# A change to a kernel

A Trainium2 kernel in Tile. Each change is traced through the code before it is run; then its result is given, and at the end why.

## The inputs

From the reference program:

~~~python
D_MODEL = 2048
BATCH = 1
SEQ = 256
DEPTH = 2
GRID_W = 64
POOL_WINDOWS = (2, 4, 8, 16)
POOL_GROUPS = 4
POOL_GROUP_W = D_MODEL // 16
POOL_W = POOL_GROUPS * POOL_GROUP_W
ATT_HEAD_DIM = 128
ATT_HEADS = (D_MODEL - POOL_W) // ATT_HEAD_DIM
ATT_KV_HEADS = 4
ATT_GROUP = ATT_HEADS // ATT_KV_HEADS
Q_W = ATT_HEADS * ATT_HEAD_DIM
KV_W = ATT_KV_HEADS * ATT_HEAD_DIM
Q_BLOCK = 128
ROPE_THETA = 10000.0
AB_IN_W = POOL_W + Q_W + 2 * KV_W
AB_OUT_W = POOL_W + Q_W
MLSTM_HEADS = 8
MLSTM_HEAD_DIM = D_MODEL // MLSTM_HEADS
MLSTM_W = MLSTM_HEADS * MLSTM_HEAD_DIM
MLSTM_CHUNK = 64
C_IN_W = 4 * MLSTM_W + 4 * MLSTM_HEADS
FORGET_BIAS = 3.0
D_FF = 5632
CONV_WIDTH = 3
NORM_EPS = 1e-6
kernel_name = "hybrid_pool_gqa_mlstm_convffn_encoder"
_drawn_inputs = setup_inputs
def setup_inputs(seed: int = 0) -> dict:
    key = jax.random.key(seed)
    ks = jax.random.split(key, 20)
    n_even = (DEPTH + 1) // 2
    n_odd = DEPTH // 2
    f32 = jnp.float32
    def dense(k, shape, fan_in):
        return jax.random.normal(k, shape, f32) * (fan_in ** -0.5)
    def gain(k, shape):
        return 1.0 + 0.02 * jax.random.normal(k, shape, f32)
    x = jax.random.normal(ks[0], (BATCH, SEQ, D_MODEL), f32)
    norm_mix = gain(ks[1], (DEPTH, D_MODEL))
    norm_ffn = gain(ks[2], (DEPTH, D_MODEL))
    w_in_ab = dense(ks[3], (n_even, D_MODEL, AB_IN_W), D_MODEL)
    pool_w = dense(ks[4], (n_even, POOL_GROUPS, POOL_GROUP_W, POOL_GROUP_W), POOL_GROUP_W)
    pool_scale = gain(ks[5], (n_even, POOL_W))
    q_norm = gain(ks[6], (n_even, ATT_HEAD_DIM))
    k_norm = gain(ks[7], (n_even, ATT_HEAD_DIM))
    w_out_ab = dense(ks[8], (n_even, AB_OUT_W, D_MODEL), AB_OUT_W)
    w_in_c = dense(ks[9], (n_odd, D_MODEL, C_IN_W), D_MODEL)
    gate_base = jnp.array([0.0, FORGET_BIAS, 0.0, FORGET_BIAS], f32)[None, :, None]
    b_gate_c = (gate_base + 0.1 * jax.random.normal(ks[10], (n_odd, 4, MLSTM_HEADS), f32)).reshape(
        n_odd, 4 * MLSTM_HEADS
    )
    h_norm_c = gain(ks[11], (n_odd, MLSTM_W))
    w_out_c = dense(ks[12], (n_odd, MLSTM_W, D_MODEL), MLSTM_W)
    w_up = dense(ks[13], (DEPTH, D_MODEL, 2 * D_FF), D_MODEL)
    conv_w = dense(ks[14], (DEPTH, CONV_WIDTH, 2 * D_FF), CONV_WIDTH)
    conv_b = 0.02 * jax.random.normal(ks[15], (DEPTH, 2 * D_FF), f32)
    w_down = dense(ks[16], (DEPTH, D_FF, D_MODEL), D_FF)
    return {
        "x": x,
        "norm_mix": norm_mix,
        "norm_ffn": norm_ffn,
        "w_in_ab": w_in_ab,
        "pool_w": pool_w,
        "pool_scale": pool_scale,
        "q_norm": q_norm,
        "k_norm": k_norm,
        "w_out_ab": w_out_ab,
        "w_in_c": w_in_c,
        "b_gate_c": b_gate_c,
        "h_norm_c": h_norm_c,
        "w_out_c": w_out_c,
        "w_up": w_up,
        "conv_w": conv_w,
        "conv_b": conv_b,
        "w_down": w_down,
    }
def setup_inputs(seed=0):
    import zlib
    import numpy as np
    out = dict(_drawn_inputs(seed))
    spreads = {}
    factors = {'pool_scale': 4.151,
     'q_norm': 8.0,
     'k_norm': 8.0,
     'h_norm_c': 23.05,
     'norm_ffn': 3.138,
     'conv_b': 3.208}
    for name, (base, spread) in spreads.items():
        noise = np.random.default_rng([zlib.crc32(name.encode()), seed]).standard_normal(out[name].shape)
        drawn = base * np.exp(spread * noise) if base else spread * noise
        out[name] = jnp.asarray(drawn.astype(out[name].dtype))
    for name, factor in factors.items():
        out[name] = (out[name] * factor).astype(out[name].dtype)
    return out
~~~

## The kernel

This version passes the check below. Parts that the changes do not touch are left out, as marked.

~~~python
from contextlib import ExitStack
import numpy as np
import concourse.bass as bass
import concourse.tile as tile
from concourse import mybir
from concourse._compat import with_exitstack
F32 = mybir.dt.float32
F32R = mybir.dt.float32r
AF = mybir.ActivationFunctionType
ALU = mybir.AluOpType
AX = mybir.AxisListType
PSUM = bass.MemoryType.PSUM
P = 128
D = 2048
S = 256
KT = D // P
# ... lines 17 to 19 left out
HD = 128
# ... lines 21 to 26 left out
DFF = 5632
FT = DFF // P
FCH = [4, 8, 8, 8, 8, 8]
CH = 8
NEG = -1.0e30
NGATE = 96 + 8
# ... lines 33 to 40 left out
C_PSC = C_CONV + 2 * 88 * 4
# ... lines 42 to 44 left out
A_COS = A_QN + 512
# ... lines 46 to 48 left out
M_MSK = 0
# ... lines 50 to 71 left out
class Stream:
# ... lines 73 to 85 left out
    def load(self, pieces=1):
# ... lines 87 to 94 left out
        if pair and got[0][0] == got[1][0] == "half" and got[0][1] is got[1][1] and got[0][2] == 0:
            sync.dma_start(self.raw.both(j), got[0][1].rearrange("p (a n) -> p a n", a=2))
        else:
            for k, e in enumerate(got):
                w, kind, src = self.raw.at(j + k), e[0], e[1]
                if kind == "half":
# ... lines 101 to 125 left out
        pin, sync, add = self.tc.keep_in_program_order, self.nc.sync, self.nc.gpsimd
# ... lines 127 to 161 left out
    def split(self, then=None):
# ... lines 163 to 171 left out
        if pair:
            w, hl = self.raw.both(self.w[i][0]), self.hls.both(j)
            self.nc.scalar.copy(hl[:, :, 0], w)
            self.nc.vector.tensor_sub(hl[:, :, 1], w, hl[:, :, 0].bitcast(F32))
        else:
            w, hl = self.raw.at(self.w[i][0]), self.hls.at(j)
            for c in range(0, width, n):
                (self.nc.vector.tensor_copy if i + c == 0 else self.nc.scalar.copy)(
# ... lines 180 to 211 left out
    def add(self, gen, delay=0.0):
# ... lines 213 to 242 left out
def trunk(ctx: ExitStack, tc: tile.TileContext, gx, xT, xn, call, catt, cml, weights, make, out):
# ... lines 244 to 253 left out
    sm1 = pool("small1", 1)
# ... lines 255 to 283 left out
    def rsqrt(ss, n, scale, name):
        t = smp.tile([P, n], F32, tag=f"rv{n}", name=f"rv_{name}")
        v.tensor_scalar(t, ss, scale, EPS, ALU.mult, ALU.add)
# ... lines 287 to 291 left out
        v.tensor_scalar(e, e, -0.5, 1.5, ALU.mult, ALU.add)
# ... lines 293 to 298 left out
    wps = psp.tile([P, 512], F32, tag="ps", name="wps")
    wact = smp.tile([P, 8], F32, tag="qss", name="wact")
    a.activation(wact, mhalf, AF.Copy)
    for i in range(WARM):
        pe.matmul(wps[:, :256], warm[:, :P], warm, start=True, stop=True, skip_group_check=True)
    class Norm:
        def __init__(self, n):
# ... lines 306 to 308 left out
            self.blocks, self.R, self.rcol = 0, None, None
# ... lines 310 to 315 left out
        def block(self, b):
            for k in (4 * b, 4 * b + 2):
                tr = psp.tile([P, 2, S], F32, tag="ps", name=f"xt{self.n}_{k}")
                for j in range(2):
                    for t in range(2):
                        c = (k + j) * P
                        pe.transpose(tr[:, j, t * P : t * P + P], x[:, t, c : c + P], ident)
                for j in range(2):
                    self.parts(k + j, tr[:, j])
# ... lines 325 to 330 left out
        def high(self, j, src, gn):
            a.activation(self.xx[:, j, 0, :], src, AF.Copy, scale=gn)
        def low(self, j, src, gn):
            v.scalar_tensor_tensor(
                self.xx[:, j, 1, :], src, gn,
                self.xx[:, j, 0, :].bitcast(F32), ALU.mult, ALU.subtract)
        def squares(self, b):
            for t in range(2):
                sq = sm1.tile([P, 512], F32, tag="sq", name=f"sq{self.n}_{b}{t}")
                a.activation(sq, x[:, t, b * 512 : b * 512 + 512], AF.Square, accum_out=self.ss[:, t, b : b + 1])
        def finish(self):
# ... lines 342 to 347 left out
            if n % 2 == 0:
                rr = dram.tile([2, P], F32, tag="rr", name=f"rr{n}")
                g.dma_start(rr.rearrange("t p -> p t"), self.rcol)
                R = sm1.tile([P, S], F32, tag="R", name=f"R{n}")
                g.dma_start(R.rearrange("p (t q) -> p t q", t=2), rr.unsqueeze(0).to_broadcast([P, 2, P]))
                self.R = R
                return
            dg = sm1.tile([P, 2 * P + 16], F32, tag="dg", name=f"dg{n}")[:, : 2 * P]
# ... lines 356 to 359 left out
            pr = psp.tile([P, 512], F32, tag="ps", name=f"npr{n}")
            mm(pr[:, 0:S], ones, dg.rearrange("p a b -> p (a b)"), True, True)
            R = sm1.tile([P, S], F32, tag="R", name=f"R{n}")
            v.tensor_copy(R, pr[:, 0:S])
            self.R = R
    def stat_group(act, kts, name):
        ps = mmp.tile([P, 2, 2, S], F32, tag="mm", name=name)
# ... lines 367 to 398 left out
        ps = mmp.tile([P, 2, 512 if width > 256 else width], F32, tag="mm", name=name)
# ... lines 400 to 417 left out
    def gather(tp, ps, name):
        tb = tp.tile([P, 2, S], F32, tag="tb", name=f"tb_{name}")
        a.copy(tb, ps[:, :, 1, :])
        v.tensor_add(tb, ps[:, :, 0, :], tb)
        return tb
    def bc(ap, n):
        return ap.unsqueeze(1).to_broadcast([ap.shape[0], n, ap.shape[1]])
    def residual(ps, b, eng=None):
# ... lines 426 to 428 left out
    def out_proj(cat, norm, name, parts, ready):
        pss = [mmp.tile([P, 2, 512], F32, tag="mm", name=f"op{name}_{i}") for i in range(2)]
# ... lines 431 to 434 left out
        for b in range(NB):
            if b >= 2:
                ps = mmp.tile([P, 2, 512], F32, tag="mm", name=f"op{name}_{b}")
# ... lines 438 to 441 left out
            norm.add(b)
    def attention_layer(norm, nxt):
        with ExitStack() as es:
            def lp(name, bufs):
                return es.enter_context(tc.tile_pool(name=name, bufs=bufs, reuse_waits="tile"))
            kp, tp, t1p = lp("att_c", 1), lp("att_t", 2), lp("att_1", 1)
# ... lines 448 to 451 left out
            def block(ps, ti, dst, name):
                rot = tp.tile([P, 2, 512], F32, tag="rot", name=f"rot_{name}")
                ss = smp.tile([P, 8], F32, tag="qss", name=f"qss_{name}")
                sq = sm1.tile([P, 512], F32, tag="sq", name=f"hsq_{name}")[:, :P]
                for t in range(2):
                    for h in range(4):
                        a.activation(sq, ps[:, t, h * P : h * P + P], AF.Square,
                                     accum_out=ss[:, 4 * t + h : 4 * t + h + 1])
                for t in range(2):
# ... lines 461 to 467 left out
                    v.tensor_mul(rot[:, t, :].rearrange("p (h d) -> p h d", h=4),
                                 ps[:, t, :].rearrange("p (h d) -> p h d", h=4), bc(tab[:, ti, t], 4))
                    v.tensor_add(rot[:, t, :], rot[:, t, :], t2)
                yield 9.5
                def scales():
                    s3 = ss.rearrange("p (t h) -> p t h", t=2)
                    rc = norm.rcol.unsqueeze(2).to_broadcast([P, 2, 4])
                    for _ in range(2):
# ... lines 476 to 481 left out
                if name == "k":
                    yield from wv.wait(lambda: norm.blocks == NB)
                    fin = norm.finish()
# ... lines 485 to 491 left out
                for h2 in range(2):
                    if name != "k":
                        yield from wv.take("qt")
                    tr = psp.tile([P, 2, S], F32, tag="ps", name=f"tr_{name}{h2}")
                    for h in range(2):
                        for t in range(2):
                            c = (2 * h2 + h) * P
                            pe.transpose(tr[:, h, t * P : t * P + P], rot[:, t, c : c + P], ident)
                    d = dst(h2)
                    a.copy(d[:, 0], tr)
                    v.tensor_sub(d[:, 1], tr, d[:, 0].bitcast(F32))
# ... lines 503 to 508 left out
            def head(h, qt, hh, kt, vt, rq):
                yield from wv.take("pr")
                kv = h // GROUP
                sc = psp.tile([P, 2, S], F32, tag="ps", name=f"sc{h}")
# ... lines 513 to 521 left out
                v.scalar_tensor_tensor(mx, mx, -1.0, sl, ALU.mult, ALU.mult)
                pr = tp.tile([P, 2, S], F32, tag="pr", name=f"pr{h}")
                sm = smp.tile([P, 2], F32, tag="sm", name=f"sm{h}")
                for t in range(2):
                    a.activation(pr[:, t, :], sc[:, t, :], AF.Exp, bias=mx[:, t : t + 1], scale=sl[:, t : t + 1],
                                 accum_out=sm[:, t : t + 1])
                v.reciprocal(sm, sm)
                for t in range(2):
                    a.activation(pr[:, t, :], pr[:, t, :], AF.Copy, scale=sm[:, t : t + 1])
# ... lines 531 to 535 left out
                tr = psp.tile([P, 2, S], F32, tag="ps", name=f"ptr{h}")
                for s_ in range(2):
                    for t in range(2):
                        pe.transpose(tr[:, s_, t * P : t * P + P], pr[:, t, s_ * P : s_ * P + P], ident)
                pt = tp.tile([P, 2, 2, S], F32R, tag="pt", name=f"pt{h}")
                a.copy(pt[:, 0], tr)
                v.tensor_sub(pt[:, 1], tr, pt[:, 0].bitcast(F32))
# ... lines 543 to 545 left out
                ov = psp.tile([P, 2, S], F32, tag="ps", name=f"ov{h}")
                for s_ in range(2):
                    v_h = vt[:, 0, s_, kv * P : kv * P + P]
                    v_l = vt[:, 1, s_, kv * P : kv * P + P]
                    mm(ov[:, 0, :], v_h, pt[:, 0, s_, :], s_ == 0, False)
                    mm(ov[:, 0, :], v_h, pt[:, 1, s_, :], False, False)
                    mm(ov[:, 0, :], v_l, pt[:, 0, s_, :], False, s_ == 1)
                c = cat(4 + h)
                a.copy(c[:, 0, :], ov[:, 0, :])
                v.tensor_sub(c[:, 1, :], ov[:, 0, :], c[:, 0, :].bitcast(F32))
                done.add(h)
            def xx(k):
                return norm.xx[:, k]
            def ahead(k):
                if k + 3 < KT:
                    norm.parts(k + 2, a_x[:, k + 2])
                    norm.parts(k + 3, a_x[:, k + 3])
            def x_in(b):
                nc.sync.dma_start(x[:, :, b * 512 : b * 512 + 512], xn[:, :, b * 512 : b * 512 + 512])
            def squares(k):
                if k < 4:
                    x_in(k // 2 + 2)
                if 2 <= k < 10:
                    norm.squares(k // 2 - 1)
                if k == 8:
                    norm.blocks = NB
                if k == 10:
                    nc.sync.dma_start(cst[:, C_CONV:], call[:, C_CONV:])
            def tables(k):
# ... lines 575 to 579 left out
                if k == 14:
                    for i in range(4):
                        gn = kc[:, A_QN + i * P : A_QN + (i + 1) * P]
                        tr = kc[:, A_COS + (i % 2) * 2 * P : A_COS + (i % 2 + 1) * 2 * P]
                        v.tensor_mul(tab[:, i], tr.rearrange("p (t d) -> p t d", t=2), bc(gn, 2))
# ... lines 585 to 589 left out
            def q_block(ps, qb, gap):
                yield from wv.wait(lambda: qb == 0 or f"q{qb - 1}" in done)
                qt = []
                def dst(i):
                    qt.append(tp.tile([P, 2, 2, S], F32R, tag="qt", name=f"qt{qb}{i}"))
# ... lines 595 to 602 left out
            def pool_group(ps, g2):
                if g2 == 0:
                    pw = tp.tile([P, 4, P], F32, tag="rot", name="pw")
                    a.dma_start(pw.rearrange("p g d -> p (g d)"), catt[:, A_PW : A_PW + 512])
                    inv = tp.tile([P, 4, S], F32, tag="rot", name="inv")
# ... lines 608 to 610 left out
                u = gather(tp, ps, f"pool{g2}")
                v.tensor_mul(u, u, bc(norm.R, 2))
                yield 0.6
                pad = tp.tile([P, 2, S + 16], F32, tag="q0", name=f"pad{g2}")
                for j in range(2):
# ... lines 616 to 623 left out
                    while n < w:
                        nx = t1p.tile([P, S + 16], F32, tag=(f"w{j}", f"qt2{j}")[n.bit_length() % 2],
                                      name=f"w{gi}_{n}")
# ... lines 627 to 634 left out
                py = psp.tile([P, 2, S], F32, tag="ps", name=f"py{g2}")
                for j in range(2):
                    mm(py[:, j, :], pw[:, 2 * g2 + j, :], pad[:, j, :S], True, True)
                for j in range(2):
                    c = cat(2 * g2 + j)
                    scale = cst[:, C_PSC + 2 * g2 + j : C_PSC + 2 * g2 + j + 1]
                    a.activation(c[:, 0, :], py[:, j, :], AF.Copy, scale=scale)
                    v.scalar_tensor_tensor(c[:, 1, :], py[:, j, :], scale, c[:, 0, :].bitcast(F32),
                                           ALU.mult, ALU.subtract)
                done.add(f"pool{g2}")
            kc = tp.tile([P, A_PW], F32, tag="rot", name="katt")
            g.tensor_copy(gcol, gx0[:, :NG])
            srcs = [(j, gx0[:, NG + j * S : NG + j * S + S], gx0[:, j : j + 1]) for j in range(2)]
            norm.high(*srcs[0])
            def then(j):
                norm.low(*srcs[j])
                if j == 0:
                    norm.high(*srcs[1])
# ... lines 653 to 664 left out
            vf = tp.tile([P, 2, 512], F32, tag="rot", name="vf")
            for t in range(2):
                a.activation(vf[:, t, :], ps[:, t, :], AF.Copy, scale=norm.rcol[:, t : t + 1])
            a.copy(vt[:, 0], vf)
# ... lines 669 to 682 left out
    def mlstm_layer(norm, nxt):
        with ExitStack() as es:
            def lp(name, bufs):
                return es.enter_context(tc.tile_pool(name=name, bufs=bufs, reuse_waits="tile"))
            kp, tp, t1p = lp("ml_c", 1), lp("ml_t", 2), lp("ml_1", 1)
# ... lines 688 to 692 left out
            def xx(k):
                return norm.at(k)
# ... lines 695 to 697 left out
            def gates(ps):
                gn = t1p.tile([P, 2, P], F32, tag="arg", name="gn")
                g.memset(gn, 0.0)
                for t in range(2):
                    a.activation(gn[:, t].rearrange("p (c h) -> p c h", c=4)[:, :, :MH],
                                 ps[:, t, MD : MD + 32].rearrange("p (c h) -> p c h", c=4),
                                 AF.Copy, scale=norm.rcol[:, t : t + 1])
                yield 3.0
                tr = psp.tile([P, S], F32, tag="ps", name="gtr")[:NGATE]
                for t in range(2):
                    pe.transpose(tr[:, t * P : t * P + P], gn[:, t, :NGATE], ident)
                pre = kp.tile([NGATE, S], F32, tag="pre", name="pre")
                v.tensor_scalar_add(pre, tr, kc[:NGATE, M_BG : M_BG + 1])
                ra = t1p.tile([40, 4, S], F32, tag="og", name="rows_a")
                rb = t1p.tile([40, 4, S], F32, tag="at", name="rows_b")
                la, le, ll, B, gg, M, E, on = (r[:, j, :] for r in (ra, rb) for j in range(4))
                f = gg
                a.copy(f, pre[64:104, :])
                a.activation(la, f, AF.Abs)
                a.activation(le, la, AF.Exp, scale=-1.0)
                a.activation(le, le, AF.Ln, bias=1.0)
# ... lines 719 to 722 left out
                v.tensor_tensor_scan(B[0:8], on[0:8], ll[0:8], 0.0, ALU.mult, ALU.add)
                v.tensor_tensor_scan(B[32:40, ::-1], on[32:40], ll[32:40, ::-1], 0.0, ALU.mult, ALU.add)
# ... lines 725 to 728 left out
                a.activation(E, E, AF.Exp, scale=-1.0)
# ... lines 730 to 733 left out
                cols = psp.tile([P, 2, 2, 40], F32, tag="ps", name="cols")
# ... lines 735 to 745 left out
            def scaled(ps, name, scale):
                u = gather(tp, ps, name)
                v.scalar_tensor_tensor(u, u, scale, bc(norm.R, 2), ALU.mult, ALU.mult)
                r = tp.tile([P, 2, 2, S], F32R, tag=name[0] + "hl", name=f"hl_{name}")
                a.copy(r[:, 0], u)
# ... lines 751 to 756 left out
            up = kc[:, M_MSK + 2 * P : M_MSK + 3 * P]
            masks = [low, upz, zlow, up]
            def head(h, q, kk, vt, hh):
# ... lines 760 to 771 left out
                qk = psp.tile([P, 2, S], F32, tag="ps", name=f"qk{h}")
# ... lines 773 to 779 left out
                for i, (t, d, c, n, o) in enumerate(blocks):
                    v.scalar_tensor_tensor(arg[:, o : o + n], qk[:, t, c : c + n], 1.0, arg[:, o : o + n],
                                           ALU.mult, ALU.mult, accum_out=den[:, i : i + 1])
                r = smp.tile([P, 4], F32, tag="denr", name=f"denr{h}")
                v.scalar_tensor_tensor(r, den, -1.0, den, ALU.mult, ALU.max)
# ... lines 785 to 788 left out
                v.scalar_tensor_tensor(A[:, 0, 0:P], arg[:, 0:P], r[:, 0:1], A[:, 0, 0:P], ALU.mult, ALU.add)
                v.tensor_scalar_mul(A[:, 1, :], arg[:, 3 * P : 5 * P], r[:, 2:3])
                v.scalar_tensor_tensor(A[:, 1, P:S], arg[:, 5 * P : 6 * P], r[:, 3:4], A[:, 1, P:S],
                                       ALU.mult, ALU.add)
                yield 5.0
                tr = psp.tile([P, 2, S], F32, tag="ps", name=f"atr{h}")
                for s_ in range(2):
                    for t in range(2):
                        pe.transpose(tr[:, s_, t * P : t * P + P], A[:, t, s_ * P : s_ * P + P], ident)
                at = t1p.tile([P, 2, 2, S], F32R, tag="at", name=f"at{h}")
                a.copy(at[:, 0], tr)
                v.tensor_sub(at[:, 1], tr, at[:, 0].bitcast(F32))
                yield 3.2
                av = psp.tile([P, 2, MD], F32, tag="ps", name=f"av{h}")
                for t in range(2):
                    for s_ in range(2):
                        a_h, a_l = (at[:, i, s_, t * P : t * P + P] for i in range(2))
                        vh, vl = (vt[:, i, s_, hh * MD : hh * MD + MD] for i in range(2))
                        mm(av[:, t, :], a_h, vh, t == 0 and s_ == 0, False)
                        mm(av[:, t, :], a_h, vl, False, False)
                        mm(av[:, t, :], a_l, vh, False, t == 1 and s_ == 1)
                ss = smp.tile([P, 2], F32, tag="hss", name=f"hss{h}")
                hn = tp.tile([P, 2, MD], F32, tag="hn", name=f"hn{h}")
                for t in range(2):
                    a.activation(hn[:, t, :], av[:, t, :], AF.Square, accum_out=ss[:, t : t + 1])
                r = rsqrt(ss, 2, 1.0 / MD, f"h{h}")
                for t in range(2):
                    a.activation(hn[:, t, :], av[:, t, :], AF.Copy, scale=r[:, t : t + 1])
                hns[h] = hn
            def gated(ps, heads):
                og = t1p.tile([P, 2, len(heads) * MD], F32, tag="og", name=f"og{heads[0]}")
                for t in range(2):
                    a.activation(og[:, t, :], ps[:, t, :], AF.Exp, scale=nrcol[:, t : t + 1])
                yield 1.2
                for i, h in enumerate(heads):
                    o = og[:, :, i * MD : i * MD + MD]
                    v.tensor_scalar_add(o, o, 1.0)
                    for t in range(2):
                        tc.keep_in_program_order(v.reciprocal(o[:, t], o[:, t]))
                        yield 2.5
                    yield from wv.wait(lambda: h in hns)
                    hn = hns[h]
                    tc.keep_in_program_order(v.tensor_mul(hn, hn, o))
                    yield 4.5
                    tr = psp.tile([P, 2, S], F32, tag="ps", name=f"htr{h}")
                    for e in range(2):
                        for t in range(2):
                            pe.transpose(tr[:, e, t * P : t * P + P], hn[:, t, e * P : e * P + P], ident)
                    for e in range(2):
                        c = cat(2 * h + e)
                        gn = cst[:, C_HN + 2 * h + e : C_HN + 2 * h + e + 1]
                        a.activation(c[:, 0, :], tr[:, e, :], AF.Copy, scale=gn)
                        v.scalar_tensor_tensor(c[:, 1, :], tr[:, e, :], gn, c[:, 0, :].bitcast(F32),
                                               ALU.mult, ALU.subtract)
                    done.add(h)
            hns, done = {}, set()
            wv.add(norm.finish(), 6.0)
            for hp in range(MH // 2):
                vf = t1p.tile([P, 2, 512], F32, tag="vf", name=f"mvf{hp}")
                for c, n in ((0, MD + 32), (MD, MD)) if hp == 0 else ((0, 512),):
                    ps = mov_group(xx, f"mv{hp}_{c}", n)
                    if hp + c == 0:
                        wv.until(lambda: norm.rcol is not None)
                        wv.add(gates(ps))
                    n = min(n, 512 if hp else MD)
                    for t in range(2):
                        a.activation(vf[:, t, c : c + n], ps[:, t, :n], AF.Copy, scale=norm.rcol[:, t : t + 1])
                vt = t1p.tile([P, 2, 2, 512], F32R, tag="vt", name=f"mvt{hp}")
                a.copy(vt[:, 0], vf)
                v.tensor_sub(vt[:, 1], vf, vt[:, 0].bitcast(F32))
                if hp == 0:
                    nrcol = kp.tile([P, 2], F32, tag="nrcol", name="nrcol")
                    v.tensor_scalar_mul(nrcol, norm.rcol, -1.0)
                for hh in range(2):
                    h = 2 * hp + hh
                    q = scaled(stat_group(xx, list(range(KT)), f"mq{h}"), f"q{h}", MD ** -0.5)
                    kk = scaled(stat_group(xx, list(range(KT)), f"mk{h}"), f"k{h}", 1.0)
                    wv.add(head(h, q, kk, vt, hh))
                wv.add(gated(mov_group(xx, f"mo{hp}"), [2 * hp, 2 * hp + 1]))
            def ready(i):
                wv.until(lambda: set(range(6 + 2 * i)) <= done)
            out_proj(cat, nxt, "1", ML_PARTS, ready)
    def ffn_layer(layer, norm, nxt):
        with ExitStack() as es:
            def lp(name, bufs):
# ... lines 874 to 898 stand in the diff
                    stat_part(ps, xx, list(range(4 * q, 4 * q + 4)), q == 0, q == KT // 4 - 1)
                    if q == 1:
                        yield
# ... lines 902 to 908 stand in the diff
                    ks = slice(8 * h, 8 * h + 8)
                    tc.keep_in_program_order(
                        v.tensor_add(vv[:, 0], norm.xx[:, ks, 0, :].bitcast(F32), norm.xx[:, ks, 1, :].bitcast(F32)))
                    yield 5.0
                    q = vv[:, 0].rearrange("p (a k) (t c) -> p a k t c", k=2, t=2)
                    a11, a21, a12, a22 = (q[:, :, k, t, :] for k in range(2) for t in range(2))
                    raw = vv[:, 1].rearrange("p k s -> p (k s)").rearrange("p (j a c) -> p j a c", j=4, a=4)
                    s1, s2, s3, s4 = (raw[:, j] for j in range(4))
                    v.tensor_sub(s1, a21, a22)
                    v.tensor_add(s3, a11, a21)
                    yield 3.0
                    v.scalar_tensor_tensor(s2, s1, -1.0, a11, ALU.mult, ALU.subtract)
                    v.tensor_sub(s4, s3, a12)
                    v.tensor_sub(s4, s4, a22)
                    yield 4.0
                    for j in range(4):
                        hi, lo = (sx[:, j, 4 * h : 4 * h + 4, i, :] for i in range(2))
                        a.copy(hi, raw[:, j])
                        v.tensor_sub(lo, raw[:, j], hi.bitcast(F32))
                        yield 2.0
            def product(bank, act, w, c, first, last):
                (xh, xl), (wh, wl) = act, (w[:, j, c : c + 512] for j in range(2))
                mm(bank, xh, wh, first, False)
                mm(bank, xh, wl, False, False)
                mm(bank, xl, wh, False, last)
                wv.tick(0.68)
            def block_of(k, t):
                return [norm.xx[:, k, j, t * P : t * P + P] for j in range(2)]
            def sum_of(j, p):
                return [sx[:, j, p, i, :] for i in range(2)]
            def quads(fs, c, i0, name):
                def bank(j):
                    return psp.tile([P, 512], F32, tag="ps", name=f"p{j}_{name}")
                def part(j):
                    return cp1.tile([P, 512], F32, tag=f"c{j}", name=f"c{j}_{name}")
                m = KT // 2
                r0, r1 = norm.rcol[:, 0:1], norm.rcol[:, 1:2]
                for p in range(m):
                    ends = p == 0, p == m - 1
                    if p == 0:
                        wv.until(lambda: not late)
                        late.update((0, 2))
                    hl = st.next()
                    if p == 0:
                        b1, b5 = bank(1), bank(5)
                    product(b1, block_of(2 * p, 0), hl, 0, *ends)
                    product(b5, sum_of(0, p), hl, 512, *ends)
                    hl = st.next()
                    if p == 0:
                        b6, b4 = bank(6), bank(4)
                    product(b6, sum_of(1, p), hl, 0, *ends)
                    product(b4, block_of(2 * p + 1, 1), hl, 512, *ends)
                    if p == m - 1:
                        c12, c21, c22 = part(12), part(21), part(22)
                        a.activation(c12, b1, AF.Copy, scale=n0)
                        a.activation(c21, b1, AF.Copy, scale=r1)
                        a.activation(c22, b5, AF.Copy, scale=r1)
                        v.scalar_tensor_tensor(c12, b6, n0, c12, ALU.mult, ALU.add)
                    yield
                for p in range(m):
                    hl = st.next()
                    product(b5, sum_of(3, p), hl, 512, False, p == m - 1)
                    product(b6, sum_of(2, p), hl, 0, False, p == m - 1)
                    if p == m - 1:
                        v.scalar_tensor_tensor(c21, b6, r1, c21, ALU.mult, ALU.add)
                        v.tensor_add(c22, c22, c21)
                        v.scalar_tensor_tensor(c21, b4, r1, c21, ALU.mult, ALU.subtract)
                        v.scalar_tensor_tensor(c12, b5, n0, c12, ALU.mult, ALU.add)
                    if p % 4 in (1, 2):
                        yield
                    if p % 2:
                        hl = st.next()
                        for n in range(2):
                            product(b1, block_of(2 * (p - 1 + n) + 1, 0), hl, n * 512, False, p - 1 + n == m - 1)
                        if p == m - 1:
                            c11 = part(11)
                            a.activation(c11, b1, AF.Copy, scale=r0)
                            gt = g_of(c)
                            wv.add(finish(c12, c22, fs[2:], gt, i0 + 2, name), 3.0)
                            wv.add(finish(c11, c21, fs[:2], gt, i0, name), 11.0)
# ... lines 989 to 994 stand in the diff
                        for t, src in enumerate((top, bottom)):
                            c = (2 * j + n) * P
# ... lines 997 to 1004 stand in the diff
                pss = [psp.tile([P, 512], F32, tag="ps", name=f"end{i}") for i in range(2)]
                n = len(kts)
                def terms(i, k, hl):
                    t, c0, c1 = parts[i]
                    ps = pss[i][:, : c1 - c0]
                    wh, wl = (hl[:, j, k % 2 * 512 + c0 : k % 2 * 512 + c1] for j in range(2))
                    xh, xl = (gt[:, k, j, t * P : t * P + P] for j in range(2))
                    mm(ps, xh, wh, k == kts[0], False)
                    mm(ps, xh, wl, False, False)
                    mm(ps, xl, wh, False, k == kts[-1])
                for k in kts[:-2]:
                    if k % 2 == 0:
                        hl = st.next()
                    for i in range(2):
                        terms(i, k, hl)
                hl = st.next()
                for i, (t, c0, c1) in enumerate(parts):
                    for k in kts[-2:]:
                        terms(i, k, hl)
                    xs = x[:, t, b * 512 + c0 : b * 512 + c1]
                    v.tensor_add(xs, xs, pss[i][:, : c1 - c0])
                    nc.sync.dma_start(out[:, t, b * 512 + c0 : b * 512 + c1], xs)
            def down(c, gt, b):
                kts = list(range(FCH[c]))
                last = c == len(FCH) - 1
                if last and nxt is None and b == NB - 1:
                    down_end(gt, b, kts)
                    return
                ps = mmp.tile([P, 2, 512], F32, tag="mm", name=f"dn{layer}_{c}_{b}")
                for k in range(0, len(kts), 4):
                    mov_part(ps, lambda k: gt[:, k], kts[k : k + 4], k == 0, k == len(kts) - 4)
                    if k < len(kts) - 4:
                        yield
                residual(ps, b)
                if last and nxt is None:
                    nc.sync.dma_start(out[:, :, b * 512 : b * 512 + 512], x[:, :, b * 512 : b * 512 + 512])
                elif last:
                    nxt.add(b)
                yield
            wv.add(norm.finish(), 4.0)
            sx = xsp.tile([P, 4, KT // 2, 2, P], F32R, tag="sx", name=f"sx{layer}")
            n0 = xsp.tile([P, 64], F32, tag="n0", name=f"n0_{layer}")[:, 0:1]
            def sums_ready():
                yield from wv.wait(lambda: norm.R is not None)
                v.tensor_scalar_mul(n0, norm.rcol[:, 0:1], -1.0)
                yield from sums()
            wv.add(sums_ready(), 14.0)
            st.raw.parts[1:] = [lp(f"fw{layer}", 1).tile([P, 2, CH * P], F32, tag="w", name=f"fw{layer}")]
            st.hls.parts[1:] = [lp(f"fh{layer}", 1).tile([P, 2, 2, CH * P], F32R, tag="hl", name=f"fh{layer}")]
            n = (st.n_load - st.at) % 2
            st.la, st.sa, st.wide = 9, 4, (st.n_load + n, st.at + 2 * len(_ffn_plan(layer)))
            gts, run, late = {}, {}, set()
            def g_of(c):
                if c not in gts:
                    gts[c] = actp.tile([P, 8, 2, S], F32R, tag=f"B{c % 2}", name=f"g{layer}_{c}")
                return gts[c]
            for step in _ffn_plan(layer):
                kind, c = step[:2]
                key = step[:3]
                if key not in run:
                    f0 = sum(FCH[:c])
                    run[key] = (up(f0 + step[2], g_of(c), step[2]) if kind == "n" else
                                down(c, gts[c], step[2]) if kind == "d" else
                                quads([f0 + 4 * step[2] + j for j in range(4)], c, 4 * step[2], f"{layer}_{c}{step[2]}"))
                next(run[key], None)
            for e in run.values():
                assert next(e, None) is None
            st.la, st.sa, st.wide = 5, 2, None
    norms = [Norm(0), None]
    norms[1] = Norm(1)
    attention_layer(norms[0], norms[1])
    norms.append(Norm(2))
    ffn_layer(0, norms[1], norms[2])
    norms.append(Norm(3))
    mlstm_layer(norms[2], norms[3])
    ffn_layer(1, norms[3], None)
def _stat(w, kts):
    k = len(kts)
    t = w.reshape(k, P, 2, P)[:, :, :, :]
    return t.reshape(k // 4, 4, P, 2, P).transpose(0, 2, 1, 3, 4).reshape(k // 4, P, CH * P)
# ... lines 1085 to 1110 left out
def _up_chunks(w):
    t = w.reshape(KT // 4, 4, P, 2, FT, P)
    return np.ascontiguousarray(t.transpose(4, 0, 2, 1, 3, 5)).reshape(FT * (KT // 4), P, CH * P)
# ... lines 1114 to 1124 left out
def _ffn_plan(layer):
    slots = []
    for c, n in enumerate(FCH):
        fill = [("n", c, i) for i in range(n) if not any(u[0] == c and u[1] == i // 4 for u in UNITS[layer])]
        if c:
            per = len(fill) // NB
            fill = sum(([*fill[per * b : per * b + per], ("d", c - 1, b)] for b in range(NB)), [])
            if c == 2 and any(u[:2] == (1, 1) for u in UNITS[layer]):
# ... lines 1133 to 1135 left out
    here = [[] for _ in slots]
    one, two = KT // 2, KT * 3 // 8
    for c, h, lo, hi, kind in UNITS[layer]:
        long = 1.25 if kind == 3 else 1.0
        step = (hi - lo - 1.5) / (one * long + two)
        for k in range(one + two):
# ... lines 1142 to 1151 left out
def _quad_chunks(w, units):
    four, last = [], []
    for c, h, *_ in units:
        f = sum(FCH[:c]) + 4 * h
        t = w.reshape(KT // 2, 2, P, 2, FT, P)[:, :, :, :, f : f + 4]
# ... lines 1157 to 1161 left out
def _ffn_order(layer, up, dn, four, last):
# ... lines 1163 to 1165 left out
    for step in _ffn_plan(layer):
# ... lines 1167 to 1169 left out
        for n in (n, n + 1):
            if kind == "n":
                seq.append(up[(sum(FCH[:c]) + i) * 4 + n])
# ... lines 1173 to 1176 left out
            u = [e[:2] for e in UNITS[layer]].index((c, i))
            made = UNITS[layer][u][4]
# ... lines 1179 to 1182 left out
            q, key = four[u, at], f"{layer}{c}{i}_{at}"
            if n >= 2 * m:
                seq.append(("made", ((key, 1, 2), q[:, 1024:1536])) if made == 1 else ("left", q[:, 512:1536]))
            elif n % 2:
                seq.append(("made", ((key, 2, 4),)) if made in (1, 2) else ("chain", q[:, 1024:2048]))
            else:
                seq.append((("made", "have")[made == 3], (q[:, 0:512], (key, 0, 1))) if made else ("sum", q[:, 0:1024]))
    return seq
def _pairs(layer, four):
    return [(f"{layer}{c}{h}_{p}", made, four[u, p]) for u, (c, h, _, _, made) in enumerate(UNITS[layer]) if made
            for p in range(KT // 2)]
def _make_steps(make, pairs, places):
    for (key, kind, q), (at, gap) in zip(pairs, places):
        for part in range(4):
            make.setdefault(at + part * gap, []).append((key, kind, part, q))
def _constants():
    rows = S // GRID_W
    row = np.repeat(np.arange(rows), GRID_W).astype(np.float32)
    col = np.tile(np.arange(GRID_W), rows).astype(np.float32)
    half = HD // 2
    inv = (1.0 / (np.float32(THETA) ** (np.arange(0, half, 2, dtype=np.float32) / np.float32(half)))).astype(np.float32)
    ar, ac = row[:, None] * inv[None, :], col[:, None] * inv[None, :]
    ang = np.concatenate([ar, ar, ac, ac], axis=-1).astype(np.float32)
    cos, sin = np.cos(ang), np.sin(ang)
    sign = np.tile(np.repeat(np.array([-1.0, 1.0], np.float32), 32), 2)
    sin = sin * sign[None, :]
    cs = np.stack([cos.reshape(2, P, HD), sin.reshape(2, P, HD)])
    cs = cs.transpose(2, 0, 1, 3).reshape(P, 512).astype(np.float32)
    t = np.arange(S)
    cnt = np.stack([np.clip(t + w // 2, 0, S) - np.clip(t - w // 2, 0, S) for w in WINDOWS])
    invc = np.broadcast_to((np.float32(1.0) / cnt.astype(np.float32)).reshape(1, -1), (P, 4 * S))
    i = np.arange(P)
    low = np.where(i[None, :] <= i[:, None], 0.0, NEG).astype(np.float32)
    up = np.where(i[None, :] >= i[:, None], 0.0, NEG).astype(np.float32)
    z = np.zeros((P, P), np.float32)
    masks = np.concatenate([z, low, up, z], axis=1)
    return cs, invc, masks
def kernel(**inputs):
    import concourse.bacc as _bacc
    from concourse.bass_utils import run_bass_kernel_spmd as _run
    f32 = np.float32
    i = {k: np.ascontiguousarray(val) for k, val in inputs.items()}
    cs, invc, masks = _constants()
    def per_part(vec):
        return vec.reshape(-1, P).T
    gains = np.concatenate(
        [per_part(i[n][l]) for l in range(2) for n in ("norm_mix", "norm_ffn")], axis=1)
    conv = []
    for l in range(2):
        parts = [per_part(i["conv_w"][l, j]) for j in range(3)] + [per_part(i["conv_b"][l])]
        conv.append(np.stack(parts, axis=2).reshape(P, 88 * 4))
    call = np.concatenate(
        [np.eye(P, dtype=f32), np.ones((P, P), f32)] + conv
        + [per_part(i["pool_scale"][0]), per_part(i["h_norm_c"][0])], axis=1)
    assert call.shape[1] == NC_ALL
    def rolled(vec):
        return vec.reshape(2, 2, 32)[:, ::-1].reshape(HD)
    def rep(vec):
        return np.broadcast_to(vec.reshape(1, -1), (P, vec.size))
    qn, kn = i["q_norm"][0], i["k_norm"][0]
    catt = np.concatenate(
        [rep(qn), rep(rolled(qn)), rep(kn), rep(rolled(kn)), cs,
         i["pool_w"][0].transpose(1, 0, 2).reshape(P, 512), invc], axis=1)
    assert catt.shape[1] == NC_ATT
    bgate = np.zeros((2, 2, 32), f32)
    bgate[:, :, :MH] = i["b_gate_c"][0].reshape(2, 2, MH).transpose(1, 0, 2)
    cml = np.concatenate([masks, bgate.reshape(P, 1)], axis=1)
    wgate = i["w_in_c"][0][:, 4 * D :].reshape(KT, P, 2, 2, MH).transpose(1, 0, 3, 2, 4).reshape(P, KT, 32)
    wv0 = i["w_in_c"][0][:, 2 * D : 2 * D + MD].reshape(KT, P, MD).transpose(1, 0, 2)
    m_g = np.concatenate([wv0, wgate], axis=2).reshape(P, KT * (MD + 32))
    a_in, a_out = _att_chunks(i["w_in_ab"][0], i["w_out_ab"][0])
    m_in, m_out = _ml_chunks(i["w_in_c"][0], i["w_out_c"][0])
    xT = i["x"][0].T.reshape(KT, P, S).transpose(1, 0, 2)
    arrays = {
        "gx": np.concatenate([gains, xT[:, 0:2].reshape(P, 2 * S)], axis=1), "xT": xT[:, 2:],
        "xn": i["x"][0].reshape(2, P, D).transpose(1, 0, 2),
        "call": call, "catt": catt, "cml": cml, "m_g": m_g,
        "a_in": a_in, "a_out": a_out, "m_in": m_in, "m_out": m_out,
    }
    for l in range(2):
        arrays[f"up{l}"] = _two(_up_chunks(i["w_up"][l]))
# ... lines 1264 to 1270 stand in the diff
        return [("plain", t[name][j]) for j in range(arrays[name].shape[0])]
    def halves(name):
        return [("half", e, h) for e in (t[name][j] for j in range(arrays[name].shape[0])) for h in range(2)]
    def ffn(l):
        return _ffn_order(l, halves(f"up{l}"), halves(f"dn{l}"), t[f"q{l}"], t[f"b{l}"])
    n = 3 * (MD + 32)
    vg = [("plain", t["m_g"][:, c : min(c + n, m_g.shape[1])]) for c in range(0, m_g.shape[1], n)]
    pairs = [_pairs(l, t[f"q{l}"]) for l in range(2)]
    att, ml = chunks("a_in") + chunks("a_out"), vg + chunks("m_in") + chunks("m_out")
    weights = att + ffn(0)
    places = [[(24 + 13 * k // 2, 3) for k in range(8)] + [(76 + 9 * k, 4) for k in range(8)]
              + [(150 + 4 * k, 2) for k in range(8)] + [(180 + 10 * k, 5) for k in range(8)]
              + [(264 + 8 * k, 4) for k in range(8)]]
    at = len(weights) + len(ml)
    places.append([(at - 240 + 11 * k, 5) for k in range(7)] + [(at - 162 + 38 * k // 5, 4) for k in range(21)]
                  + [(at + 17 * k, 8) for k in range(12)])
    make = {}
    for l in range(2):
        _make_steps(make, pairs[l], places[l])
    weights = weights + ml + ffn(1)
    with tile.TileContext(nc, schedule_with_timeline_sim=True) as tc:
        trunk(tc, t["gx"], t["xT"], t["xn"], t["call"], t["catt"], t["cml"], weights, make, o)
    r = _run(nc, [{f"in_{k}": val for k, val in arrays.items()}], core_ids=[0])
    y = r.results[0]["out"]
    return np.ascontiguousarray(y.transpose(1, 0, 2)).reshape(1, S, D)
~~~

## The check

Each version is built for the chip and then run in the instruction-level simulator with its race detector on. The run must end, and the outputs must be finite and agree with the reference within bounds. A version can fail by a data race, a semaphore race, a deadlock, NaN or inf, wrong values, a read of memory that it has not written, or a refusal by the build. The simulator fills memory that was never written with NaN and refuses most reads of bytes that still belong to an earlier tile. Tile gives a tile its slot at its first write; tiles of one tag take their slots in the order in which the code first writes them, while other ready work may be reordered; a deadlock over slots is found when the kernel is built. The race detector takes semaphore waits and drains, with what follows from them, as order. Queue order serves between TensorE's matmuls and transposes, except in the row-tile case below; on another engine it does not order a compute instruction's write after an earlier compute instruction's read, whatever the distance. It also counts as data races, when nothing orders them, two engines on one PSUM bank and 32-partition quadrant, reads included; two matmuls from different row tiles of one tiling mode into one bank and quadrant; and two Pool instructions in which different Q7 cores both read or both write the same 16 partitions, the cores being counted from each operand's start partition. A wait on an engine's compute instruction covers its earlier compute instructions. Most reads of SBUF or PSUM bytes last written under another tensor's name are refused, padding included.

## Change 1, to the kernel above

~~~diff
--- before.py
+++ after.py
@@ -874,25 +874,29 @@
                 return es.enter_context(tc.tile_pool(name=name, bufs=bufs, reuse_waits="tile"))
             tp = lp(f"ff{layer}", 2)
             xsp = cp1 = lp(f"fs{layer}", 1)
+            half = [None]
             def cw(tl, j):
                 c = C_CONV + layer * 88 * 4 + tl * 4 + j
                 return cst[:, c : c + 1]
             def xx(k):
                 return norm.at(k)
-            def tail(u, f, gt, i):
-                y = tp.tile([P, 2, S], F32, tag="y", name=f"y{layer}_{f}")
+            def taps(u, f, y):
+                t0 = sm1.tile([P, 2, S], F32, tag="sq", name=f"t0_{layer}_{f}")
                 for j in range(2):
                     tl = f + j * FT
-                    a.activation(y[:, j, :], u[:, j, :], AF.Identity, scale=cw(tl, 1), bias=cw(tl, 3))
-                    v.scalar_tensor_tensor(y[:, j, 1:S], u[:, j, 0 : S - 1], cw(tl, 0), y[:, j, 1:S],
-                                           ALU.mult, ALU.add)
-                    v.scalar_tensor_tensor(y[:, j, 0 : S - 1], u[:, j, 1:S], cw(tl, 2), y[:, j, 0 : S - 1],
-                                           ALU.mult, ALU.add)
-                s_ = y[:, 0, :]
+                    a.activation(y[:, j], u[:, j], AF.Identity, scale=cw(tl, 1), bias=cw(tl, 3))
+                    a.activation(t0[:, j], u[:, j], AF.Copy, scale=cw(tl, 0))
+                    a.activation(u[:, j], u[:, j], AF.Copy, scale=cw(tl, 2))
+                v.tensor_add(y[:, :, 1:S], y[:, :, 1:S], t0[:, :, 0 : S - 1])
+                v.tensor_add(y[:, :, 0 : S - 1], y[:, :, 0 : S - 1], u[:, :, 1:S])
+            def gates(y, gt, i):
+                s_, g = y[:, :, 0], gt[:, i : i + 2]
                 a.activation(s_, s_, AF.Silu)
-                v.tensor_mul(s_, s_, y[:, 1, :])
-                a.copy(gt[:, i, 0, :], s_)
-                v.tensor_sub(gt[:, i, 1, :], s_, gt[:, i, 0, :].bitcast(F32))
+                v.tensor_mul(s_, s_, y[:, :, 1])
+                a.copy(g[:, :, 0], s_)
+                v.tensor_sub(g[:, :, 1], s_, g[:, :, 0].bitcast(F32))
+            def two(tag, f):
+                return cp1.tile([P, 2, 2, S], F32, tag=tag, name=f"{tag}{layer}_{f}")
             def up(f, gt, i):
                 ps = mmp.tile([P, 2, 2, S], F32, tag="mm", name=f"up{layer}_{f}")
                 for q in range(KT // 4):
@@ -902,7 +906,11 @@
                 wv.until(lambda: norm.R is not None)
                 u = gather(tp, ps, f"up{layer}_{f}")
                 v.tensor_mul(u, u, bc(norm.R, 2))
-                tail(u, f, gt, i)
+                if i % 2 == 0:
+                    half[0] = two("yn", f)
+                taps(u, f, half[0][:, i % 2])
+                if i % 2:
+                    gates(half[0], gt, i - 1)
             def sums():
                 vv = actp.tile([P, 2, KT // 2, S], F32, tag="B1", name=f"v{layer}")
                 for h in range(2):
@@ -989,6 +997,7 @@
                         if p % 4 == 3:
                             yield
             def finish(top, bottom, fs, gt, i0, name):
+                y = two("yf", fs[0])
                 for n, f in enumerate(fs):
                     tr = psp.tile([P, 2, S], F32, tag="ps", name=f"tr{layer}_{f}")
                     for j in range(2):
@@ -997,8 +1006,9 @@
                             pe.transpose(tr[:, j, t * P : t * P + P], src[:, c : c + P], ident)
                     u = tp.tile([P, 2, S], F32, tag="tb", name=f"tb_{layer}_{f}")
                     a.copy(u, tr)
-                    tail(u, f, gt, i0 + n)
+                    taps(u, f, y[:, n])
                     yield 4.0
+                gates(y, gt, i0)
                 late.discard(i0 % 4)
             def down_end(gt, b, kts):
                 parts = [(0, 0, 512), (1, 0, 512)]
@@ -1264,7 +1274,7 @@
         arrays[f"dn{l}"] = _two(_down_chunks(i["w_down"][l]))
         arrays[f"q{l}"], arrays[f"b{l}"] = _quad_chunks(i["w_up"][l], UNITS[l])
     arrays = {k: np.ascontiguousarray(val) for k, val in arrays.items()}
-    nc = _bacc.Bacc("TRN2", target_bir_lowering=False, num_devices=1, dynamic_dma_scratch_size=4096)
+    nc = _bacc.Bacc("TRN2", target_bir_lowering=False, num_devices=1, dynamic_dma_scratch_size=2048)
     t = {k: nc.dram_tensor(f"in_{k}", val.shape, F32, kind="ExternalInput").ap() for k, val in arrays.items()}
     o = nc.dram_tensor("out", (P, 2, D), F32, kind="ExternalOutput").ap()
     def chunks(name):
~~~

### Trace

1. The hunks, in order.
 - Hunk 1 adds `half = [None]`. It replaces `tail` by `taps(u, f, y)`, `gates(y, gt, i)` and `two(tag, f)`. Tag `y` ([P,2,S], pool `tp`, 2 slots) goes away. `t0` [P,2,S] joins tag `sq` of `sm1` (1 slot). `two` makes [P,2,2,S] tiles in `cp1` (1 slot).
 - Hunk 2: `up` fills one half of a `yn` tile per feature and calls `gates` on odd i.
 - Hunk 3: `finish` takes a `yf` tile at its start.
 - Hunk 4: `finish` calls `taps(u, f, y[:, n])` for two features, then `gates(y, gt, i0)` after the second `yield 4.0`.
 - Hunk 5: `dynamic_dma_scratch_size` goes from 4096 to 2048.

2. Shapes in `taps`. `half[0][:, i % 2]` of [P,2,2,S] is [P,2,S], so `y[:, j]` is [P,256], as are `u[:, j]` and `t0[:, j]`. `y[:, :, 1:S]` and `t0[:, :, 0 : S - 1]` are both [P,2,255]. The same holds for `y[:, :, 0 : S - 1]` and `u[:, :, 1:S]`. All three access patterns start at partition 0 in SBUF, so the second-input quadrant rule of the Trainium skill (VectorE) is met.

3. Values of the convolution. Output s needs u[s-1]·w0 + u[s]·w1 + u[s+1]·w2 + b. At s=0, y holds u[0]·w1+b. The first add begins at 1, so there is no left term; the second adds w2·u[1]. At s=100 the first add brings t0[99]=w0·u[99], the second u'[101]=w2·u[101]. At s=255 the first add brings w0·u[254] and the second stops at 254. This equals the removed form.

4. Does the in-place `a.activation(u[:, j], u[:, j], AF.Copy, scale=cw(tl, 2))` spoil an earlier read? `y[:, j]` and `t0[:, j]` both read `u[:, j]` before it in code, and j=1 touches other columns. The accesses are through one Tile tile, whose read-then-write dependencies are tracked, so the overwrite is ordered after both reads. The source and destination of the overwrite coincide element for element. The adds come after in code and see the scaled u. This suspicion closes.

5. Written bytes. `t0` is written over all 512 columns by two activations before the add reads 0..254 of each half. `y[:, j]` is written in full for j=0,1. Both are therefore written under their new names before any read.

6. `gates`: `s_ = y[:, :, 0]` is [P,2,S], the gate branch (j=0) of two features. `y[:, :, 1]` is the value branch. `g = gt[:, i : i + 2]` is [P,2,2,S]; `g[:, :, 0]` is the high part of features i and i+1, `g[:, :, 1]` the low part. Is `g` confused with the gpsimd name? It is local to `gates`, whose other calls use only `a` and `v`. The F32R high part is still produced by an engine copy, and the bitcast keeps the element size. `gt` has 8 features, so i=6 gives 6:8, in bounds.

7. Pairing in `up`. Fill holds i in whole groups of four, since the exclusion goes by `i // 4`. First trip i=0: `half[0]` becomes a new `yn`, taps write half 0. Trip i=1: half 1, then `gates(half[0], gt, 0)`. A trip i=4, 5, where fill holds them: the same with i-1=4. Last i=7, where fill holds it: gates at 6. With fill of 4 in a chunk c of 1 or more, per=1 and, except at c=2, a `down(c-1)` stands between i=0 and i=1; it reads `gts[c-1]`, whose last pair has closed. FCH[0]=4 is even too. No half is left without gates, provided the plan keeps a feature's steps in order (lines of the plan are left out).

8. `yn` slot. One slot; the next even feature's first write waits until the previous `gates` has read. That gates call stands earlier in code, so the wait points backwards and no cycle arises from it.

9. `yf` slot. Two finishes are added together: `wv.add(finish(c12, c22, ...), 3.0)` and `wv.add(finish(c11, c21, ...), 11.0)`. Nominal times: the first does taps at 3 and 7 and gates at 11; the second begins taps at 11. Can the second write `yf` in code before the first's gates? That is possible with small drift. The second tile's first write then waits for release of the first, which needs gates already able to run: both taps are in code, and gates takes no slot besides `gt`. Tile may move that ready work ahead, so this is a stall, not a cycle.

10. Tag `sq` together with `yf`. A cycle would need the second finish's `t0` written before the first finish's second `t0`: the slot would wait for an add into the second `yf`, which waits on the first gates. Nominally 7 against 11 leaves about 4 units of margin, where products tick 0.68. The worker's code is left out, so this remains only a possibility. `wv.until(lambda: not late)` keeps the next quad's finishes out until both `late.discard` calls have run.

11. Later gates. `down` has no wait on `late`; it reads `gt[:, k]` as the plan places it. Formerly a feature's `gt` was emitted with its own tail, at about 11 and 15 for the second finish; now both come at about 19. Would a `down` of that chunk be traced before it? The table UNITS and the worker are left out. Downs of chunk c start inside chunk c+1, after one or two more features of fill, except for the last chunk. The printed lines show a smaller margin, but no crossing.

12. Slot of `gt`. Its first write may be a `gates` call. The downs of c-2 stand in the fill of chunk c-1, before any feature of c. The removed form also held its y tiles on that same slot, and the new `yn` wait is released by the same earlier downs.

13. Tag `sq` with other users: `norm.squares` and the attention `sq` are 512 columns, 2048 bytes; `t0` is 2·256·4 = 2048 bytes. The slot does not grow. Each user writes before it is reread, and squares never reads it.

14. Space. Removed: 2·2048 = 4096 B. Added: `yn` 4096 + `yf` 4096 = 8192 B. Net +4096 B in the layer, with 2048 B given back by the scratch, so +2048 B. The total cannot be formed from the printed pools.

15. Scratch of 2048 B per partition. Printed gpsimd DMAs are small: `rr` moves 256 elements and the broadcast makes 128 runs. The Trainium skill has descriptors of 16 B over 16 partitions per ring, so 2048·16/16 = 2048 descriptors per side, if the whole size serves each ring partition. The accumulating DMAs of the made sums are in left-out lines; their 128-partition pieces would fit at a row per descriptor.

16. Weighing. No certain fault was found. The open risks are, in order: the build's space or ring limit, then a `down` traced before the later `gates`, then the `sq`/`yf` interleaving. The riskiest new access is the single-slot `yf` shared by two live finishes. It is held by the order of the first's two taps before the second's start, with `gates(y, gt, i0)` dependent on nothing newer. The forecast is a pass.

Verdict before the run: it passes the check (chance of passing: 70 in 100).

### Result

The version passed the check.

## Why change 1 passed

A near version deadlocked:

~~~text
DeadlockException: Deadlock detected!
Tile tb_0_34_6258 (needed by I-6264, InstTensorCopy from kernel.py::1009) is waiting for a slot of tag 'tb' of pool 'fs0' (bufs=1); all of that tag's slots are held by tb_0_30_6065.
Tile p1_0_51_6500 (needed by I-6502, InstMatmult from kernel.py::283) is waiting for a slot of tag 'ps' of pool 'ps' (bufs=4); all of that tag's slots are held by tr0_32_6374, tr0_33_6386, tr0_34_6259, tr0_35_6273.
If the tiles on a line above must be live at the same time, raise bufs= for their tag or give some of them another tag.
  line 1302, in kernel: with tile.TileContext(nc, schedule_with_timeline_sim=True) as tc:
~~~

From that version to this one (the hunks that bear on the fault; one other is left out):

~~~diff
--- before.py
+++ after.py
@@ -873,5 +873,6 @@
             def lp(name, bufs):
                 return es.enter_context(tc.tile_pool(name=name, bufs=bufs, reuse_waits="tile"))
-            tp = xsp = cp1 = lp(f"fs{layer}", 1)
+            tp = lp(f"ff{layer}", 2)
+            xsp = cp1 = lp(f"fs{layer}", 1)
             half = [None]
             def cw(tl, j):
@@ -896,6 +896,6 @@
                 a.copy(g[:, :, 0], s_)
                 v.tensor_sub(g[:, :, 1], s_, g[:, :, 0].bitcast(F32))
-            def two(f):
-                return tp.tile([P, 2, 2, S], F32, tag="tb", name=f"tb_{layer}_{f}")
+            def two(tag, f):
+                return cp1.tile([P, 2, 2, S], F32, tag=tag, name=f"{tag}{layer}_{f}")
             def up(f, gt, i):
                 ps = mmp.tile([P, 2, 2, S], F32, tag="mm", name=f"up{layer}_{f}")
@@ -905,13 +905,11 @@
                         yield
                 wv.until(lambda: norm.R is not None)
+                u = gather(tp, ps, f"up{layer}_{f}")
+                v.tensor_mul(u, u, bc(norm.R, 2))
                 if i % 2 == 0:
-                    half[0] = two(f)
-                u = half[0]
-                a.copy(u[:, i % 2], ps[:, :, 1, :])
-                v.tensor_add(u[:, i % 2], ps[:, :, 0, :], u[:, i % 2])
+                    half[0] = two("yn", f)
+                taps(u, f, half[0][:, i % 2])
                 if i % 2:
-                    u4 = u.rearrange("p n j s -> p (n j) s")
-                    v.tensor_mul(u4, u4, bc(norm.R, 4))
-                    tail(u, f - 1, gt, i - 1)
+                    gates(half[0], gt, i - 1)
             def sums():
                 vv = actp.tile([P, 2, KT // 2, S], F32, tag="B1", name=f"v{layer}")
@@ -1000,5 +998,5 @@
                             yield
             def finish(top, bottom, fs, gt, i0, name):
-                u = two(fs[0])
+                y = two("yf", fs[0])
                 for n, f in enumerate(fs):
                     tr = psp.tile([P, 2, S], F32, tag="ps", name=f"tr{layer}_{f}")
@@ -1007,8 +1005,9 @@
                             c = (2 * j + n) * P
                             pe.transpose(tr[:, j, t * P : t * P + P], src[:, c : c + P], ident)
-                    a.copy(u[:, n], tr)
-                    yield 1.0
-                tail(u, fs[0], gt, i0)
-                yield 3.0
+                    u = tp.tile([P, 2, S], F32, tag="tb", name=f"tb_{layer}_{f}")
+                    a.copy(u, tr)
+                    taps(u, f, y[:, n])
+                    yield 4.0
+                gates(y, gt, i0)
                 late.discard(i0 % 4)
             def down_end(gt, b, kts):
~~~

The easiest break is a pair tile kept open over yields. `up` fills half a tile at even `i` and closes it only at odd `i`. In the near version that tile and `finish`'s input both came from `tp.tile([P, 2, 2, S], F32, tag="tb", ...)`, with one slot. The message shows `tb_0_34` waiting while `tb_0_30` holds the slot. Four transposed tiles, `tr0_32` to `tr0_35`, hold every `ps` slot until copied out, so `p1_0_51` has no bank. The message does not print the edge that closes the cycle.

Here `gather` and `finish` take a `tb` tile per feature from a two-slot pool, and `taps` uses it up within the same step. What stays open over yields is `half[0] = two("yn", f)` in `up` and `y = two("yf", fs[0])` in `finish`. With separate tags, draining `tr` never waits for an open `up` pair. The next `yn` waits only for a `gates` call already written, and a `yf` only for an earlier `finish`. The deciding rule is the tag and slot rule of the check, together with the message.

The trace in hindsight. The forecast was right. Steps 7 to 9 decided it: pairs close, and `yn` and `yf` wait only on earlier users. The trace never names the main hazard, an `up` pair open while `finish` must drain `ps`; it closes `yn` and `yf` apart and never says that the separate tags matter. Step 12's "before any feature of c" ignores quads, which the left-out UNITS table places; the message shows chunk 5's bank `p1_0_51` being requested while `tb_0_30`, of chunk 4, is held. Steps 9 to 11 rest on the left-out worker, and step 15 on unseen DMAs and a guess at ring size. The pass settles space, the scratch size, the `down` order and the `sq`/`yf` interleaving for this build and simulator; the chip was not run.

To carry over. When a change batches two steps into one tile held across yields, check whether any other generator needs that tag's slot to drain PSUM tiles while that tile is open.
